# A change to a kernel

A Trainium2 kernel in Tile. Each change is traced through the code before it is run; then its result is given, and at the end why.

## The inputs

From the reference program:

~~~python
D_MODEL = 1024
BATCH = 1
SEQ = 256
DEPTH = 2
HEAD_DIM = 64
ROPE_THETA = 10000.0
RET_HEADS = 4
RET_DK = 64
RET_DV = 64
RET_CHUNK = 128
SWA_Q_HEADS = 6
SWA_KV_HEADS = 2
SWA_WINDOW = 128
SWA_BLOCK = 128
MLA_HEADS = 6
MLA_Q_RANK = 384
MLA_KV_RANK = 256
MLA_NOPE = 64
MLA_ROPE = 32
MLA_V = 64
MLA_BLOCK = 128
RET_W = RET_HEADS * RET_DV
SWA_W = SWA_Q_HEADS * HEAD_DIM
MLA_W = MLA_HEADS * MLA_V
D_MIX = RET_W + SWA_W + MLA_W
IN_SIZES = (
    RET_HEADS * RET_DK,
    RET_HEADS * RET_DK,
    RET_W,
    RET_W,
    SWA_Q_HEADS * HEAD_DIM,
    SWA_KV_HEADS * HEAD_DIM,
    SWA_KV_HEADS * HEAD_DIM,
    MLA_Q_RANK,
    MLA_KV_RANK,
    MLA_ROPE,
)
IN_COLS = sum(IN_SIZES)
N_EXPERTS = 16
N_GROUPS = 4
EXPERTS_PER_GROUP = N_EXPERTS // N_GROUPS
TOP_K = 2
D_EXPERT = 256
DEEPNORM_ALPHA = (2 * DEPTH) ** 0.25
DEEPNORM_BETA = (8 * DEPTH) ** -0.25
LN_EPS = 1e-5
RMS_EPS = 1e-6
NEG_INF = -1e30
kernel_name = "hymba_style_ret_swa_mla_grouped_moe_deepnorm"
def setup_inputs(seed: int = 0) -> dict:
    key = jax.random.key(seed)
    ks = jax.random.split(key, 20)
    f32 = jnp.float32
    nrm = lambda k, shape, s: jax.random.normal(k, shape, f32) * s
    return {
        "x": nrm(ks[0], (BATCH, SEQ, D_MODEL), 1.0),
        "w_in": nrm(ks[1], (DEPTH, D_MODEL, IN_COLS), D_MODEL ** -0.5),
        "ret_gn_w": 1.0 + nrm(ks[2], (DEPTH, RET_W), 0.02),
        "swa_sinks": nrm(ks[3], (DEPTH, SWA_Q_HEADS), 0.5),
        "mla_q_norm_w": 1.0 + nrm(ks[4], (DEPTH, MLA_Q_RANK), 0.02),
        "mla_kv_norm_w": 1.0 + nrm(ks[5], (DEPTH, MLA_KV_RANK), 0.02),
        "mla_w_uq": nrm(ks[6], (DEPTH, MLA_Q_RANK, MLA_HEADS * (MLA_NOPE + MLA_ROPE)), MLA_Q_RANK ** -0.5),
        "mla_w_ukv": nrm(ks[7], (DEPTH, MLA_KV_RANK, MLA_HEADS * (MLA_NOPE + MLA_V)), MLA_KV_RANK ** -0.5),
        "w_out": nrm(ks[8], (DEPTH, D_MIX, D_MODEL), DEEPNORM_BETA * D_MIX ** -0.5),
        "ln1_g": 1.0 + nrm(ks[9], (DEPTH, D_MODEL), 0.02),
        "ln1_b": nrm(ks[10], (DEPTH, D_MODEL), 0.02),
        "router_w": nrm(ks[11], (D_MODEL, N_EXPERTS), D_MODEL ** -0.5),
        "router_bias": nrm(ks[12], (N_EXPERTS,), 0.01),
        "exp_w_gate_up": nrm(ks[13], (DEPTH, N_EXPERTS, D_MODEL, 2 * D_EXPERT), D_MODEL ** -0.5),
        "exp_w_down": nrm(ks[14], (DEPTH, N_EXPERTS, D_EXPERT, D_MODEL), DEEPNORM_BETA * D_EXPERT ** -0.5),
        "ln2_g": 1.0 + nrm(ks[15], (DEPTH, D_MODEL), 0.02),
        "ln2_b": nrm(ks[16], (DEPTH, D_MODEL), 0.02),
    }
def setup_inputs(seed=0):
    import zlib
    import numpy as np
    out = dict(_drawn_inputs(seed))
    spreads = {}
    factors = {'ret_gn_w': 8.0, 'swa_sinks': 8.0, 'mla_q_norm_w': 6.004, 'mla_kv_norm_w': 5.941}
    for name, (base, spread) in spreads.items():
        noise = np.random.default_rng([zlib.crc32(name.encode()), seed]).standard_normal(out[name].shape)
        drawn = base * np.exp(spread * noise) if base else spread * noise
        out[name] = __import__('jax').numpy.asarray(drawn.astype(out[name].dtype))
    for name, factor in factors.items():
        out[name] = (out[name] * factor).astype(out[name].dtype)
    return out
~~~

## The kernel

This version passes the check below. Parts that the changes do not touch are left out, as marked.

~~~python
import math
from contextlib import ExitStack
import numpy as np
import concourse.bass as bass
import concourse.tile as tile
from concourse import mybir
from concourse._compat import with_exitstack
F32 = mybir.dt.float32
F32R = mybir.dt.float32r
BF = mybir.dt.bfloat16
I32 = mybir.dt.int32
AF = mybir.ActivationFunctionType
OP = mybir.AluOpType
AX = mybir.AxisListType
DEPTH, D, S, C = 2, 1024, 256, 2336
NE, F = 16, 256
ALPHA = (2 * DEPTH) ** 0.25
LN_EPS, RMS_EPS = 1e-5, 1e-6
NEG = -1e30
CAP = 32
BIG, PICK = 1e30, 2e30
MLA_SCALE = 96.0 ** -0.5
SWA_SCALE = 0.125
K_COSR, K_SINR, K_COSM, K_SINM, K_CM, K_WIN, K_SLOT, K_KEEP = 0, 128, 256, 320, 384, 640, 896, 928
K_TRI, K_DEC, K_ID, K_N = 928, 1056, 2080, 2208
# ... lines 26 to 28 left out
    def trig(d, oc, os):
        inv = f(10000.0) ** (-np.arange(0, d, 2, dtype=f) / f(d))
        for t in range(2):
            ang = (np.arange(128, dtype=f) + f(128 * t))[:, None] * inv.astype(f)[None, :]
            c, s = np.cos(ang).astype(f), np.sin(ang).astype(f)
            out[:, oc + t * d:oc + (t + 1) * d] = np.concatenate([c, c], 1)
            out[:, os + t * d:os + (t + 1) * d] = np.concatenate([-s, s], 1)
# ... lines 36 to 51 left out
class Arena:
    def __init__(self, n):
        self.segs = [[0, n, 0]]
        self.used = {}
        self.clock = 0
    def take(self, n, top=False):
        fit = [s for s in self.segs if s[1] >= n]
        if not fit:
            return None
        if top:
            s = max(fit, key=lambda s: s[0])
        else:
            low = [s for s in fit if s[0] < LOW]
            after = [s for s in low if s[0] >= self.clock]
            s = (after or low or [min(fit, key=lambda s: s[1])])[0]
            self.clock = s[0] + n
        if top:
            off = s[0] + s[1] - n
        else:
            off = s[0]
            s[0] += n
        s[1] -= n
        if s[1] == 0:
            self.segs.remove(s)
        self.used[off] = n
        return off
    def give(self, off):
        n = self.used.pop(off)
        self.segs.append([off, n, 0])
        self.segs.sort()
        out = []
        for s in self.segs:
            if out and out[-1][0] + out[-1][1] == s[0]:
                out[-1][1] += s[1]
            else:
                out.append(s)
        self.segs = out
class Buf:
    def __init__(self, nc, base, arena, n, name, top=False):
        self.off = arena.take(n, top)
        assert self.off is not None, (name, n, arena.segs)
        self.nc, self.base, self.arena, self.n, self.name, self.t = nc, base, arena, n, name, {}
    def whole(self, dt):
        if dt not in self.t:
            w = 2 if dt == BF else 1
            h = self.nc.alloc_sbuf_tensor_at(self.name + {F32: "", F32R: "_r", BF: "_b"}[dt], [128, self.n * w], dt,
                                             offset=self.base + 4 * self.off)
            self.t[dt] = h.ap()
        return self.t[dt]
    @property
    def ap(self):
        return self.whole(F32)
    def v(self, a=0, b=None, *dims, r=False):
        p = self.whole(F32R if r else F32)[:, a:self.n if b is None else b]
        if len(dims) == 2:
            p = p.rearrange("p (a b) -> p a b", b=dims[1])
        elif len(dims) == 3:
            p = p.rearrange("p (a b c) -> p a b c", b=dims[1], c=dims[2])
        return p
    def part(self, a, b, dt):
        if (a, b, dt) not in self.t:
            h = self.nc.alloc_sbuf_tensor_at(f"{self.name}_{a}_{b}_{dt.name}", [128, (b - a) * (2 if dt == BF else 1)], dt,
                                             offset=self.base + 4 * (self.off + a))
            self.t[a, b, dt] = h.ap()
        return self.t[a, b, dt]
    def free(self):
        self.arena.give(self.off)
    def split(self):
        self.sub = Arena(self.n)
        return self
def f_(ap):
    return ap.bitcast(F32)
def dram(ap, off, dims):
    return bass.AP(tensor=ap.tensor, offset=ap.offset + off, ap=[list(d) for d in dims])
ARENA = 53200
UNIT = 4096
LN1 = "aa", "dd"
SLG = "aa"
HC = "aa", "aa"
OC = 0
OS = 1
LN2 = (("dd", "dd"), ("dd", "dd")), (("dd", "dd"), ("dd", "dd"))
EP = 0
# ... lines 135 to 137 left out
YB = 2
SUBE = "pp", "pp"
SUBN = 1
SUBH = "aa"
EVE = "aaaaaaaa", "adadadad"
LAG = 2
AHEAD = 4
RE = "ppp", "ppp"
NU = 11
LOW = ARENA - NU * UNIT
LIM = (2, 5, 6, 7, 8)
IFH = 2
NYE = 2
@with_exitstack
def hybrid_decoder_kernel(ctx: ExitStack, tc: tile.TileContext, x, w_in, ret_gn_w, swa_sinks,
                          mla_q_norm_w, mla_kv_norm_w, mla_w_uq, mla_w_ukv, w_out, ln1_g, ln1_b,
                          router_w, router_bias, exp_w_gate_up, exp_w_down, ln2_g, ln2_b, const, out,
                          probe=None):
    nc = tc.nc
    psum = ctx.enter_context(tc.tile_pool(name="ps", bufs=1, space=bass.MemoryType.PSUM))
    base = (nc.sbuf_base + 31) // 32 * 32
    nc.alloc_sbuf_tensor("slab", [128, ARENA], F32)
    P = psum.tile([128, 8, 512], F32, name="psum")
    arena = Arena(ARENA)
    nb = [0]
    def alloc(n, name, top=None, within=None):
        if within is not None:
            nb[0] += 1
            return Buf(nc, base + 4 * within.off, within.sub, n, f"{name}_{nb[0]}", True)
        if top is None:
            top = n >= 4096
        nb[0] += 1
        return Buf(nc, base, arena, n, f"{name}_{nb[0]}", top)
    act, dve, pe, gp = nc.scalar, nc.vector, nc.tensor, nc.gpsimd
    def copy(e, o, i):
        return act.activation(o, i, AF.Copy) if e is act else e.tensor_copy(o, i)
    def behind(earlier, *later):
        for i in later:
            tc.add_manual_dep(i.ins, earlier.ins.name, mybir.DependencyInfo(mybir.DependencyClass.NoSync, mybir.DependencyReason.DATA),
                              reason="issue order")
    hb = [None]
    Xb = alloc(2048, "x")
    X = [Xb.part(1024 * t, 1024 * t + 1024, F32) for t in range(2)]
    KB = alloc(K_KEEP, "const")
    IDR = alloc(128, "ident")
# ... lines 183 to 185 left out
    for t in range(2):
        nc.sync.dma_start(X[t], dram(x, 128 * t * D, [[D, 128], [1, D]]))
        if t == 0:
            nc.sync.dma_start(ids.ap, const[:, K_ID:K_ID + 128])
    dve.tensor_copy(idr, ids.ap)
    ids.free()
    def kc(o, n):
        return KB.v(o, o + n)
    def w_src(key):
        kind, l, i = key
        if kind == "in":
            n, o, r = width(i), 0, []
            for c in range(4):
                o = 0
                for c0, m in i:
                    r.append((2 * n * c, 2 * n * c + 2 * n, (2, n), dram(w_in, (l * D + 256 * c) * C + c0, [[C, 128], [128 * C, 2], [1, m]]),
                              slice(o, o + m)))
                    o += m
            return r
        if kind == "u":
            return ([(576 * c, 576 * c + 576, (1, 576), dram(mla_w_uq, (l * 384 + 128 * c) * 576, [[576, 128], [0, 1], [1, 576]]))
                     for c in range(3)] +
                    [(1728 + 768 * c, 2496 + 768 * c, (1, 768),
                      dram(mla_w_ukv, (l * 256 + 128 * c) * 768, [[768, 128], [0, 1], [1, 768]])) for c in range(2)])
        if kind == "out":
            return [(1024 * c, 1024 * c + 1024, (2, 512),
                     dram(w_out, (l * D + 256 * c) * D + 512 * i, [[D, 128], [128 * D, 2], [1, 512]])) for c in OUT_ORDER]
        if kind == "gu":
            g, h = i
            o = (l * NE + 4 * g) * D * 2 * F + 256 * h * 2 * F
            return [(1024 * e, 1024 * e + 1024, (2, 512), dram(exp_w_gate_up, o + e * D * 512, [[512, 128], [128 * 512, 2], [1, 512]]))
                    for e in range(4)]
        g, j = i
        o = (l * NE + 4 * g) * F * D + 512 * j
        return [(2048 * f, 2048 * f + 2048, (4, 512), dram(exp_w_down, o + 128 * f * D, [[D, 128], [F * D, 4], [1, 512]]))
                for f in range(2)]
    B4, B3, B2, B0, B1 = ((2048, 288), (1536, 128)), ((1664, 384),), ((1024, 512),), ((0, 512),), ((512, 512),)
    def width(blk):
        return sum(n for _, n in blk)
    OUT_ORDER = (3, 2, 1, 0)
    stream = []
    for l in range(DEPTH):
        stream += [("in", l, B4), ("in", l, B3), ("u", l, 0), ("in", l, B2), ("in", l, B0), ("in", l, B1),
                   ("out", l, 0), ("out", l, 1)]
        stream += [("gu", l, (0, h)) for h in range(4)]
        for g in range(1, 4):
            stream += ([("gu", l, (g, h)) for h in range(2)] + [("dn", l, (g - 1, j)) for j in range(2)] +
                       [("gu", l, (g, h)) for h in range(2, 4)])
        stream += [("dn", l, (3, j)) for j in range(2)]
    stream.reverse()
    W = {}
    live = [0]
    limit = [2]
    def pump(n=None):
        if n is not None:
            limit[0] = n
        while stream and live[0] < limit[0] * UNIT:
            key = stream.pop()
            b = alloc(UNIT, "w", True)
            live[0] += b.n
            for a, z, dims, src, *cols in w_src(key):
                o = b.part(a, z, F32).rearrange("p (a b) -> p a b", b=dims[1])
                nc.sync.dma_start(o[:, :, cols[0]] if cols else o, src)
            W[key] = b
    def wfree(key):
        b = W.pop(key)
        live[0] -= b.n
        b.free()
        pump()
    pump(LIM[0])
# ... lines 256 to 268 left out
    def hchunk(n):
        i = hstep[0] % 4
        hstep[0] += 1
        return hb[0].v(1024 * i, 1024 * i + n, r=True)
    trb = alloc(64, "tri")
    acc_i = [0]
    mis_i = [0]
    def acc():
        acc_i[0] += 1
        return (acc_i[0] - 1) % 4
    def mis():
        mis_i[0] += 1
        return 4 + (mis_i[0] - 1) % 4
    def transpose(o, i, n=128):
        pe.transpose(o, i, ident[:n, :n] if n != 128 else ident)
    first = [None]
    def load(o, src, after=None):
        i = nc.scalar.dma_start(o, src)
        if after is not None:
            behind(after, i)
    def norm_rows(l, g, b, after=None):
        for j, src in enumerate((g, b)):
            o, i = gbA.part(1024 * j, 1024 * j + 1024, F32), dram(src, l * D, [[0, 128], [1, D]])
            if after is None:
                nc.sync.dma_start(o, i)
            else:
                load(o, i, after)
    SX, GT, SMB = alloc(72, "route2"), alloc(1024, "gt"), alloc(256, "sm")
    MKB = [alloc(8, "mk") for t in range(2)]
# ... lines 298 to 304 left out
    def stat(n):
        if st_i[0] + n > 256:
            st_i[0] = 0
        o = st_i[0]
        st_i[0] += n
        return st.v(o, o + n)
    def rstd(var, eps, n, scale=1.0):
        a, b = stat(n), stat(n)
        dve.tensor_scalar(a, var, scale, eps, op0=OP.mult, op1=OP.add)
        last_pow[0] = gp.tensor_tensor(b, a, mhalf[:, 0:n], op=OP.pow)
        return b
# ... lines 316 to 319 left out
    def ln_stats(t, j, z):
        last_stats[0] = dve.bn_stats(lnst[:, t, 6 * j:6 * j + 6], z)
    class LayerNorm:
        def __init__(self, t, src, how):
            self.t, self.src, self.how = t, src, how
            self.mv = stat(2)
            dve.bn_aggr(self.mv, lnst[:, t].rearrange("p (a b) -> p a b", b=6))
            self.rs = rstd(self.mv[:, 1:2], LN_EPS / ALPHA ** 2, 1)
            self.pow = last_pow[0]
            if "a" in how[0] + how[1]:
                self.nm = stat(1)
                dve.scalar_tensor_tensor(self.nm, self.mv[:, 0:1], -1.0, self.rs, op0=OP.mult, op1=OP.mult)
        def half(self, j):
            js = slice(512 * j, 512 * j + 512)
            return X[self.t][:, js], *(gbA.part(1024 * i, 1024 * i + 1024, F32)[:, js] for i in range(2))
        def first(self):
            for j in range(2):
                o, g, b = self.half(j)
                if self.how[j][0] == "a":
                    act.activation(o, self.src[j], AF.Identity, bias=self.nm, scale=self.rs)
                else:
                    self.firsts = dve.scalar_tensor_tensor(o, self.src[j], self.mv[:, 0:1], g, op0=OP.subtract, op1=OP.mult)
        def second(self, after=None, halves=(0, 1)):
            for j in halves:
                o, g, b = self.half(j)
                if self.how[j][0] == "a":
                    for e, y, op in zip(self.how[j][1:], (g, b), (OP.mult, OP.add)):
                        (gp if e == "p" else dve).tensor_tensor(o, o, y, op=op)
                else:
                    i = dve.scalar_tensor_tensor(o, o, self.rs, b, op0=OP.mult, op1=OP.add)
                    if after is not None:
                        behind(after, i)
                    self.seconds = i
    def norm_of(t):
        mv = stat(2)
        dve.bn_aggr(mv, lnst[:, t].rearrange("p (a b) -> p a b", b=6))
        rs = rstd(mv[:, 1:2], LN_EPS, 1)
        nm = stat(1)
        gp.tensor_scalar(nm, mv[:, 0:1], rs, -1.0, op0=OP.mult, op1=OP.mult)
        return mv, rs, nm
    def normalize(t, how, mv, rs, nm):
        for j in range(2):
            z = X[t][:, 512 * j:512 * j + 512]
            if how[j] == "a":
                act.activation(z, z, AF.Identity, bias=nm, scale=rs)
            else:
                dve.tensor_scalar(z, z, mv[:, 0:1], rs, op0=OP.subtract, op1=OP.mult)
# ... lines 367 to 383 left out
    def split_w(b, o, n, h=None, e=None, after=None):
        h = hchunk(n) if h is None else h
        w, wl = b.part(o, o + n, F32), b.part(o, o + n, F32R)
        first[0] = act.activation(h, w, AF.Copy)
        i = (e or dve).tensor_tensor(wl, w, f_(h), op=OP.subtract)
        if after is not None:
            behind(after, i)
        last_split[0] = i
        return h, wl
    last_split = [None]
    early = []
    def mm3(o, xh, xl, wh, wl, first, last):
        pe.matmul(o, xh, wh, start=first, stop=False)
        pe.matmul(o, xh, wl, start=False, stop=False)
        pe.matmul(o, xl, wh, start=False, stop=last)
    def rope(o, i, cos, sin, nh, d):
        h = d // 2
        t2 = alloc(nh * d, "rope")
        tv = t2.v(0, None, nh, d)
        cb = cos[:, None, :].to_broadcast([128, nh, d])
        for s in range(2):
            dve.tensor_mul(tv[:, :, s * h:s * h + h], i[:, :, h - s * h:d - s * h],
                           sin[:, None, s * h:s * h + h].to_broadcast([128, nh, h]))
        dve.tensor_mul(o, i, cb)
        gp.tensor_tensor(o, o, tv, op=OP.add)
        t2.free()
    def mixers(l):
        if hb[0] is None:
            hb[0] = alloc(4096, "h")
        XHL = alloc(4096, "xT")
        XH, XL = XHL.v(0, 2048, 8, 256, r=True), XHL.v(2048, 4096, 8, 256, r=True)
# ... lines 415 to 422 left out
            def products(t, k):
                h, lo = hs[k // 2]
                wh, wl = (y[:, (k % 2) * n:(k % 2 + 1) * n] for y in (h, lo))
                mm3(P[:, banks[t], :n], XH[:, k, 128 * t:128 * t + 128], XL[:, k, 128 * t:128 * t + 128], wh, wl, k == 0, k == 7)
# ... lines 427 to 453 left out
        def rms(t, p, n, dst):
            junk = alloc(n, "junk")
            ss = stat(1)
            act.activation(junk.ap, p, AF.Square, accum_out=ss)
            rs = rstd(ss, RMS_EPS, 1, 1.0 / n)
            act.activation(dst, p, AF.Copy, scale=rs)
            junk.free()
        SV = alloc(256, "sv")
        sv = SV.v(0, None, 2, 128)
        CKV = alloc(512, "ckv")
        ckv = CKV.v(0, None, 2, 256)
        KPE = alloc(64, "kpe")
        kpe = KPE.v(0, None, 2, 32)
        def ev4(t, p):
            rms(t, p[:, 0:256], 256, ckv[:, t])
            copy(dve, sv[:, t], p[:, 288:416])
            rope(kpe[:, t:t + 1], p[:, 256:288][:, None, :], kc(K_COSM + 32 * t, 32), kc(K_SINM + 32 * t, 32), 1, 32)
        def ev3(c, p):
            g = gq[:, c:c + 1]
            act.activation(cqH[:, c], p, AF.Copy, scale=g)
            dve.scalar_tensor_tensor(cqL[:, c], p, g, f_(cqH[:, c]), op0=OP.mult, op1=OP.subtract)
            act.activation(sq[:, c], p, AF.Square)
# ... lines 476 to 489 left out
        FRONT = alloc(4096, "front").split()
        CT = alloc(2560, "cT", within=FRONT)
        cqH, cqL = CT.v(0, 768, 3, 256, r=True), CT.v(768, 1536, 3, 256, r=True)
        ckH, ckL = CT.v(1536, 2048, 2, 256, r=True), CT.v(2048, 2560, 2, 256, r=True)
        Q = alloc(1152, "mq", within=FRONT)
# ... lines 495 to 505 left out
        LAT = alloc(4096, "latent").split()
        KT = alloc(1536, "kT", within=LAT)
# ... lines 508 to 522 left out
        SQT = alloc(768, "sqT")
        sqT = SQT.v(0, None, 3, 256)
        kvv = zpad.v(0, None, 4, 256)
        def ev2(c, p):
            if c < 3:
                copy(act if c % 2 else dve, sqT[:, c], p)
                return
            for kv in range(2):
                for u in range(2):
                    copy(act if u else dve, kvv[64 * u:64 * u + 64, 2 * kv + u], p[64 * kv:64 * kv + 64])
        project_T(B2, ev2)
        wu = W[("u", l, 0)]
        V = alloc(768, "mv", within=LAT)
# ... lines 536 to 568 left out
        QT = alloc(1536, "qT", within=LAT)
# ... lines 570 to 577 left out
        MIX = alloc(4096, "mixT")
# ... lines 579 to 619 left out
        def latent(pr):
            banks = [mis(), mis()]
            for u in range(2):
                h, b = 2 * pr + u, banks[u]
                pe.matmul(P[:, b, 0:128], qT[:96, h, 0:128], kT[:96, h, 0:128], start=True, stop=True)
                pe.matmul(P[:, b, 128:384], qT[:96, h, 128:256], kT[:96, h, :], start=True, stop=True)
            attend(5 + pr, [P[:, b, 0:128] for b in banks], [P[:, b, 128:384] for b in banks], banks, kc(K_CM, 256), MLA_SCALE,
                   lambda u, t: v[:, t, 2 * pr + u, :])
        def window(pr):
            banks = [mis(), mis()]
            kvs = [(2 * pr + u) // 3 for u in range(2)]
            for t in range(2):
                n = 128 * (t + 1)
                kk = kvv[:, 2 * kvs[0]:2 * kvs[0] + 2, 0:n] if kvs[0] == kvs[1] else kvv[:, 0:4:3, 0:n]
                pe.matmul(P[:, banks[t], 0:2 * n], sqT[:, pr, 128 * t:128 * t + 128], kk, start=True, stop=True)
            attend(2 + pr, [P[:, banks[0], 128 * u:128 * u + 128] for u in range(2)],
                   [P[:, banks[1], 256 * u:256 * u + 256] for u in range(2)], banks, kc(K_WIN, 256), SWA_SCALE,
                   lambda u, t: sv[:, t, 64 * kvs[u]:64 * kvs[u] + 64], 2 * pr)
# ... lines 638 to 649 left out
        RQK = alloc(1024, "rqk")
        rqk = RQK.v(0, None, 2, 512)
        def ev0(t, p):
            rope(rqk[:, t].rearrange("p (h d) -> p h d", d=64), p.rearrange("p (h d) -> p h d", d=64),
                 kc(K_COSR + 64 * t, 64), kc(K_SINR + 64 * t, 64), 8, 64)
# ... lines 655 to 659 left out
        RV = alloc(512, "rv")
        rv = RV.v(0, None, 2, 256)
        RG = alloc(512, "rg")
        rg = RG.v(0, None, 2, 256)
        def ev1(t, p):
            copy(act, rv[:, t], p[:, 0:256])
            th = alloc(256, "tanh")
            act.activation(th.ap, p[:, 256:512], AF.Tanh, scale=0.5)
            dve.scalar_tensor_tensor(th.ap, th.ap, 1.0, p[:, 256:512], op0=OP.add, op1=OP.mult)
            dve.scalar_tensor_tensor(rg[:, t], th.ap, 0.5, gnb.ap, op0=OP.mult, op1=OP.mult)
            th.free()
        DEC = alloc(1024, "dec")
# ... lines 672 to 675 left out
        RKT = alloc(512, "rkT")
# ... lines 677 to 687 left out
        RO = alloc(512, "ro")
        ro = RO.v(0, None, 2, 256)
        ATs = []
        for pr in range(2):
            AT = alloc(768, "AT")
# ... lines 693 to 732 left out
        R = Routing(l)
        R.guard = guard
        order = (6, 7, 5, 4, 2, 3, 0, 1)
        hs = {}
        def split_out(j, n):
            c = OUT_ORDER[n]
            h, lo = split_w(W[("out", l, j)], 1024 * c, 1024,
                            hb2.part(3072 - 1024 * n, 4096 - 1024 * n, F32R) if j else hb[0].v(1024 * n, 1024 * n + 1024, r=True))
            for i in range(2):
                hs[j, 2 * c + i] = h[:, 512 * i:512 * i + 512], lo[:, 512 * i:512 * i + 512]
        def outp(t, j, part):
            bk = 2 * t + j
            for k in order[4 * part:4 * part + 4]:
                mm3(P[:, bk, :], mH[:, k, 128 * t:128 * t + 128], mL[:, k, 128 * t:128 * t + 128],
                    hs[j, k][0], hs[j, k][1], k == order[0], k == order[-1])
        def residue(t, j):
            z = X[t][:, 512 * j:512 * j + 512]
            dve.scalar_tensor_tensor(z, z, ALPHA, P[:, 2 * t + j, :], op0=OP.mult, op1=OP.add)
            ln_stats(t, j, z)
# ... lines 752 to 770 left out
        R.xg = alloc(4096, "xg")
# ... lines 772 to 787 left out
        R.YEB = alloc(4096, "ye")
        limit[0] = LIM[4]
        wfree(("out", l, 1))
        return R
    class Routing:
        def __init__(self, l):
# ... lines 794 to 798 left out
            self.OHb = alloc(1024, "oh", within=self.unit)
            self.oh = self.OHb.v(0, None, 2, 512, r=True)
            self.XH = [alloc(1024, "x1H", within=self.unit) for t in range(2)]
            self.TH = [alloc(256, "th", within=self.unit) for t in range(2)]
            self.ATS = [alloc(256, "aT", within=self.unit) for t in range(2)]
            self.XT = alloc(512, "x1T")
            self.x1 = [[self.XH[t].whole(F32R), Xb.part(1024 * t, 1024 * t + 1024, F32R)] for t in range(2)]
            self.SM = [SMB.v(128 * t, 128 * t + 128) for t in range(2)]
            self.MK = [y.whole(BF) for y in MKB]
# ... lines 808 to 812 left out
        def bank(self, banks=None):
            if banks:
                self.bk = list(banks)
            self.bk.append(self.bk.pop(0))
            return self.bk[-1]
        def turn(self, t, j):
            self.x1T = self.XT.v(0, None, 4, 128)
            b = 2 + j if t else 4 + j
            for a in range(4):
                transpose(P[:, b, 128 * a:128 * a + 128], X[t][:, 512 * j + 128 * a:512 * j + 128 * a + 128])
            copy(act if HC[t][j] == "a" else dve, self.x1T, P[:, b].rearrange("p (a b) -> p a b", b=128))
        def products(self, t, j):
            for k in range(4 * j, 4 * j + 4):
                pe.matmul(P[:, 0 if t else 6, 0:16], self.x1T[:, k - 4 * j], rwg[:, k, 0:16], start=k == 0, stop=k == 7)
        def choose(self, t):
            m = self.SM[t]
# ... lines 829 to 842 left out
            gv, mb = m[:, 56:68], m[:, 68:92]
            dve.tensor_reduce(gv[:, 0:4], pr6, axis=AX.X, op=OP.max)
            t8 = m[:, 92:100]
            dve.max(t8, gv[:, 0:11])
            g2, m2 = m[:, 32:43], m[:, 32:54]
            dve.match_replace(g2, t8, gv[:, 0:11], PICK)
            dve.scalar_tensor_tensor(mb[:, 0:16].rearrange("p (g a) -> p g a", a=4),
                                     g2[:, 0:4][:, :, None].to_broadcast([128, 4, 4]), BIG, b4, op0=OP.subtract, op1=OP.min)
            u8 = m[:, 100:108]
            dve.max(u8, mb[:, 0:22])
            dve.match_replace(m2, u8, mb[:, 0:22], PICK)
            dve.tensor_scalar(self.MK[t], m2[:, 0:16], PICK, None, op0=OP.is_equal)
            self.norm = mv, rs, nm
        def rank(self, t):
            oh, mk = self.oh, self.MK[t]
            sc = self.SM[t][:, 0:16]
            mv, rs, nm = self.norm
            b = 2 if t else 7
            pe.matmul(P[:, b, 0:16], trib, mk, start=True, stop=True)
            q = self.qs[:, 16 * t:16 * t + 16]
            dve.scalar_tensor_tensor(q, P[:, b, 0:16], 1.0, mk, op0=OP.add, op1=OP.mult)
            dve.tensor_tensor(oh[:, t].rearrange("p (e s) -> p e s", s=CAP),
                              q[:, :, None].to_broadcast([128, 16, CAP]),
                              kc(K_SLOT, CAP)[:, None, :].to_broadcast([128, 16, CAP]), op=OP.is_equal)
            ssum = stat(1)
            gate = self.gate(t)
            dve.scalar_tensor_tensor(gate, sc, 1.0, mk, op0=OP.mult, op1=OP.mult, accum_out=ssum)
            dve.reciprocal(ssum, ssum)
            dve.tensor_scalar(gate, gate, ssum, None, op0=OP.mult)
            dve.scalar_tensor_tensor(self.gex[:, t], q, float(CAP), gate, op0=OP.is_gt, op1=OP.mult)
            normalize(t, LN1[t], mv, rs, nm)
            x1 = self.x1[t]
            for j in range(2):
                jj = slice(512 * j, 512 * j + 512)
                copy(gp if SUBH[t] == "p" else act, x1[0][:, jj], X[t][:, jj])
                (gp if SUBE[t][j] == "p" else dve).tensor_tensor(x1[1][:, jj], X[t][:, jj], f_(x1[0][:, jj]), op=OP.subtract)
        def gate(self, t):
            return self.SM[t][:, 112:128]
        def slots(self, t):
            oh = self.oh
            b = self.bank()
            for g in range(4):
                pe.matmul(P[:, b, 4 * g:4 * g + 4], f_(oh[:, t, 128 * g:128 * g + 128]), self.gate(t)[:, 4 * g:4 * g + 4],
                          start=True, stop=True)
            for e in range(4):
                q = slice(32 * e, 32 * e + 32)
                act.activation(self.gsp[q, t], P[q, b, e:16:4], AF.Copy, scale=0.5 / ALPHA)
            b = self.bank()
            for g in range(4):
                transpose(P[:, b, 128 * g:128 * g + 128], f_(oh[:, t, 128 * g:128 * g + 128]))
            copy(act if SLG[t] == "a" else dve, self.gt[:, t], P[:, b])
        def gather(self, i, t, ks, banks=None):
            if 0 in ks:
                self.bk = banks or ([0, 1, 2, 3] if t else [1, 5, 6, 7])
            xg = self.gathered(t, 8, 256)
            x1 = self.x1[t]
            for k in ks:
                b = self.bank()
                for p in range(2):
                    pe.matmul(P[:, b, 0:256], x1[p][:, 128 * k:128 * k + 128], self.oh[:, t, 256 * i:256 * i + 256],
                              start=p == 0, stop=p == 1)
                g, c = par.v(5 + k, 6 + k), par.v(13 + k, 14 + k)
                if EVE[i or t][k] == "a":
                    act.activation(xg[:, k], P[:, b, 0:256], AF.Identity, scale=g, bias=c)
                else:
                    dve.tensor_scalar(xg[:, k], P[:, b, 0:256], g, c, op0=OP.mult, op1=OP.add)
        def gathered(self, t, *dims):
            p = self.xg.part(2048 * t, 2048 * t + 2048, F32)
            if len(dims) == 2:
                return p.rearrange("p (a b) -> p a b", b=dims[1])
            return p.rearrange("p (a b c) -> p a b c", b=dims[1], c=dims[2])
        def restore(self, t):
            h, lo = self.x1[t]
            e = [gp if y == "p" else dve for y in RE[t]]
            e[0].tensor_tensor(X[t], f_(lo), f_(h), op=OP.add)
            e[1].tensor_tensor(X[t], X[t], gbA.part(0, 1024, F32), op=OP.mult)
            e[2].tensor_tensor(X[t], X[t], gbA.part(1024, 2048, F32), op=OP.add)
    def experts(R):
        l = R.l
        xg = [R.gathered(t, 8, 8, 32) for t in range(2)]
        YE = {(t, j): [R.YEB.part(1024 * (2 * t + j) + 512 * i, 1024 * (2 * t + j) + 512 * i + 512, F32R) for i in range(2)]
              for t in range(2) for j in range(2)}
        def gate_up(g, t, h):
            w = [W[("gu", l, (g, h))].part(1024 * e, 1024 * e + 1024, F32) for e in range(4)]
            for k in range(2):
                for e in range(4):
                    pe.matmul(P[32 * e:32 * e + 32, 4 + t, :], xg[t][:, 2 * h + k, 4 * (g % 2) + e], w[e][:, 512 * k:512 * k + 512],
                              start=h == 0 and k == 0, stop=h == 3 and k == 1, skip_group_check=True)
            if t:
                wfree(("gu", l, (g, h)))
            if h == 3:
                th = R.TH[t].ap
                act.activation(th, P[:, 4 + t, 0:256], AF.Tanh, scale=0.5)
                dve.scalar_tensor_tensor(th, th, 1.0, P[:, 4 + t, 0:256], op0=OP.add, op1=OP.mult)
                dve.scalar_tensor_tensor(th, th, R.gsp[:, t, g:g + 1], P[:, 4 + t, 256:512], op0=OP.mult, op1=OP.mult)
        def turn(t, b):
            for f in range(2):
                transpose(P[:, b, 128 * f:128 * f + 128], R.TH[t].v(128 * f, 128 * f + 128))
            copy(act, R.ATS[t].ap, P[:, b, 0:256])
        def down(g, t, j, b):
            w = [W[("dn", l, (g, j))].part(2048 * f, 2048 * f + 2048, F32) for f in range(2)]
            for f in range(2):
                for e in range(4):
                    pe.matmul(P[32 * e:32 * e + 32, b, :], R.ATS[t].v(128 * f + 32 * e, 128 * f + 32 * e + 32),
                              w[f][:, 512 * e:512 * e + 512], start=f == 0, stop=f == 1, skip_group_check=True)
            ys = YE[t, j]
            act.activation(ys[0], P[:, b, :], AF.Copy)
            last_ye[0] = dve.tensor_sub(ys[1], P[:, b, :], f_(ys[0]))
            if t:
                wfree(("dn", l, (g, j)))
        def combine(g, t, j):
            for i in range(2):
                pe.matmul(P[:, 2 * t + j, :], R.gt[:, t, 128 * g:128 * g + 128], YE[t, j][i],
                          start=g == 0 and i == 0, stop=g == 3 and i == 1, skip_group_check=True)
        def parts(t, j):
            z = X[t][:, 512 * j:512 * j + 512]
            hl = [(R.XH[j].part(512 * i, 512 * i + 512, F32R) if t else
                   gbA.part(1024 * j + 512 * i, 1024 * j + 512 * i + 512, F32R)) for i in range(2)]
            act.activation(hl[0], z, AF.Copy)
            dve.tensor_sub(hl[1], z, f_(hl[0]))
            return hl
        def residual(t, j, hl):
            for y in hl:
                pe.matmul(P[:, 2 * t + j, :], idr, y, start=False, stop=False, skip_group_check=True)
        gate_up(0, 0, 0)
        gate_up(0, 0, 1)
        gate_up(0, 0, 2)
        R.slots(0)
        R.rank(1)
        qm, qmx = stat(1), stat(1)
        dve.tensor_reduce(qm, R.qs, axis=AX.X, op=OP.max)
        gate_up(0, 0, 3)
        R.gather(0, 1, range(8))
        b = R.bank()
        transpose(P[0:1, b, 0:128], qm)
        dve.tensor_reduce(qmx[0:1], P[0:1, b, 0:128], axis=AX.X, op=OP.max)
        qi = stat(1).bitcast(I32)
        dve.tensor_copy(qi[0:1], qmx[0:1])
        R.slots(1)
        for h in range(4):
            gate_up(0, 1, h)
        def downs(g, t):
            for j in range(2):
                down(g, t, j, 6 + j)
        for g in range(1, 4):
            if g == 3:
                ovf = nc.values_load(qi[0:1, 0:1])
                with tc.If(ovf > CAP):
                    overflow(l, R.gex, OV)
                hl = {(t, j): parts(t, j) for t in range(2) for j in range(2)}
            gate_up(g, 0, 0)
            gate_up(g, 0, 1)
            if g == 2:
                R.gather(1, 1, range(8), [6, 7])
                R.OHb.free()
                OV = alloc(1024, "ov", within=R.unit)
                for t in range(2):
                    R.restore(t)
            for t in range(2):
                turn(t, 6 + t)
            if g > 1:
                for t in range(2):
                    for j in range(2):
                        combine(g - 2, t, j)
            if g == 3:
                for t in range(2):
                    for j in range(2):
                        residual(t, j, hl[t, j])
                norm_rows(l, ln2_g, ln2_b)
            gate_up(g, 1, 0)
            downs(g - 1, 0)
            gate_up(g, 0, 2)
            if g < 3:
                downs(g - 1, 1)
            gate_up(g, 1, 1)
            gate_up(g, 0, 3)
            if g == 1:
                R.gather(1, 0, range(8), [0, 1, 2, 3])
            gate_up(g, 1, 2)
            gate_up(g, 1, 3)
        downs(2, 1)
        R.xg.free()
        for t in range(2):
            turn(t, 4 + t)
        for t in range(2):
            for j in range(2):
                combine(2, t, j)
        def finish(j, t):
            down(3, t, j, 4 + j if t else 6 + j)
            combine(3, t, j)
            ln_stats(t, j, P[:, 2 * t + j, :])
        def norm(t):
            return LayerNorm(t, [P[:, 2 * t + i, :] for i in range(2)], LN2[l][t])
        last = l + 1 == DEPTH
        def ahead(m, e, after=None):
            if not last:
                if hb[0] is None:
                    hb[0] = alloc(4096, "h")
                n = 2 * width(B4)
                for i in range(m):
                    early.append(split_w(W["in", l + 1, B4], n * len(early), n, None, e, after))
        for t in range(2):
            finish(0, t)
        ahead(E0, dve)
        finish(1, 0)
        n0 = norm(0)
        n0.first()
        if not last:
            n0.second(halves=(0,))
            ahead(E1, gp, n0.pow)
        finish(1, 1)
        if last:
            i = last_stats[0]
        else:
            behind(n0.seconds, last_ye[0])
            n0.second(last_ye[0], halves=(1,))
        n1 = norm(1)
        if not last and E1:
            behind(last_split[0], n1.pow)
        if last:
# ... lines 1063 to 1067 left out
        R.guard.__exit__(None, None, None)
        R.YEB.free()
        R.unit.free()
        acc_i[0] = 0
    def overflow(l, gex, weights):
        x1T = gbA.part(0, 1024, F32).rearrange("p (k c) -> p k c", c=128)
        w, wd = (weights.part(512 * i, 512 * i + 512, F32) for i in range(2))
        th, a_, at = (gbA.part(1024 + 256 * i, 1280 + 256 * i, F32) for i in range(3))
        for t in range(2):
            for g in range(2):
                for a in range(4):
                    transpose(P[:, 6, 128 * a:128 * a + 128], X[t][:, 128 * (4 * g + a):128 * (4 * g + a) + 128])
                copy(act, x1T[:, 4 * g:4 * g + 4], P[:, 6].rearrange("p (a b) -> p a b", b=128))
            for e in range(NE):
                for k in range(8):
                    nc.sync.dma_start(w, dram(exp_w_gate_up, ((l * NE + e) * D + 128 * k) * 512, [[512, 128], [1, 512]]))
                    pe.matmul(P[:, 6, :], x1T[:, k], w, start=k == 0, stop=k == 7)
                act.activation(th, P[:, 6, 0:256], AF.Tanh, scale=0.5)
                dve.scalar_tensor_tensor(th, th, 1.0, P[:, 6, 0:256], op0=OP.add, op1=OP.mult)
                dve.scalar_tensor_tensor(a_, th, 0.5 / ALPHA, P[:, 6, 256:512], op0=OP.mult, op1=OP.mult)
                dve.tensor_scalar(a_, a_, gex[:, t, e:e + 1], None, op0=OP.mult)
                for f in range(2):
                    transpose(P[:, 7, 128 * f:128 * f + 128], a_[:, 128 * f:128 * f + 128])
                copy(act, at, P[:, 7, 0:256])
                for f in range(2):
                    for j in range(2):
                        nc.sync.dma_start(wd, dram(exp_w_down, ((l * NE + e) * F + 128 * f) * D + 512 * j,
                                                      [[D, 128], [1, 512]]))
                        pe.matmul(P[:, 2 * t + j, :], at[:, 128 * f:128 * f + 128], wd, start=False, stop=False,
                                  skip_group_check=True)
    trib = trb.whole(BF)
    for t in range(2):
        for c in (60, 84):
            dve.memset(SMB.v(128 * t + c, 128 * t + c + 8), BIG)
    for l in range(DEPTH):
        R = mixers(l)
        if probe is not None and probe(tc, nc, l, "mix", X, out):
            return
        experts(R)
        if probe is not None and probe(tc, nc, l, "moe", X, out):
            return
    for t in range(2):
        for j in range(2):
            nc.sync.dma_start(dram(out, 128 * t * D + 512 * j, [[D, 128], [1, 512]]), X[t][:, 512 * j:512 * j + 512])
_INS = ["x", "w_in", "ret_gn_w", "swa_sinks", "mla_q_norm_w", "mla_kv_norm_w", "mla_w_uq", "mla_w_ukv", "w_out",
        "ln1_g", "ln1_b", "router_w", "router_bias", "exp_w_gate_up", "exp_w_down", "ln2_g", "ln2_b"]
def kernel(**inputs):
    import concourse.bacc as _bacc
# ... lines 1116 to 1118 left out
    for name in _INS:
        a = np.ascontiguousarray(inputs[name])
        arrays[f"in_{name}_dram"] = a
        args.append(nc.dram_tensor(f"in_{name}_dram", a.shape, mybir.dt.from_np(a.dtype), kind="ExternalInput").ap())
    arrays["in_const_dram"] = constants()
    args.append(nc.dram_tensor("in_const_dram", (128, K_N), F32, kind="ExternalInput").ap())
    o = nc.dram_tensor("out_0_dram", (1, S, D), F32, kind="ExternalOutput").ap()
# ... lines 1126 to 1130 left out
~~~

## The check

Each version is built for the chip and then run in the instruction-level simulator with its race detector on. The run must end, and the outputs must be finite and agree with the reference within bounds. A version can fail by a data race, a semaphore race, a deadlock, NaN or inf, wrong values, a read of memory that it has not written, or a refusal by the build. The simulator fills memory that was never written with NaN and refuses most reads of bytes that still belong to an earlier tile. Tile gives a tile its slot at its first write; tiles of one tag take their slots in the order in which the code first writes them, while other ready work may be reordered; a deadlock over slots is found when the kernel is built.

## Change 1, to the kernel above

~~~diff
--- before.py
+++ after.py
@@ -59,7 +59,7 @@
         if not fit:
             return None
         if top:
-            s = max(fit, key=lambda s: s[0])
+            s = max(fit, key=lambda s: (s[1] == n, s[0]))
         else:
             low = [s for s in fit if s[0] < LOW]
             after = [s for s in low if s[0] >= self.clock]
@@ -211,14 +211,12 @@
             return [(1024 * c, 1024 * c + 1024, (2, 512),
                      dram(w_out, (l * D + 256 * c) * D + 512 * i, [[D, 128], [128 * D, 2], [1, 512]])) for c in OUT_ORDER]
         if kind == "gu":
-            g, h = i
-            o = (l * NE + 4 * g) * D * 2 * F + 256 * h * 2 * F
-            return [(1024 * e, 1024 * e + 1024, (2, 512), dram(exp_w_gate_up, o + e * D * 512, [[512, 128], [128 * 512, 2], [1, 512]]))
-                    for e in range(4)]
-        g, j = i
+            g, k = i
+            o = (l * NE + 4 * g) * D * 2 * F + 128 * k * 2 * F
+            return [(0, 2048, (4, 512), dram(exp_w_gate_up, o, [[512, 128], [D * 512, 4], [1, 512]]))]
+        g, j, f = i
         o = (l * NE + 4 * g) * F * D + 512 * j
-        return [(2048 * f, 2048 * f + 2048, (4, 512), dram(exp_w_down, o + 128 * f * D, [[D, 128], [F * D, 4], [1, 512]]))
-                for f in range(2)]
+        return [(0, 2048, (4, 512), dram(exp_w_down, o + 128 * f * D, [[D, 128], [F * D, 4], [1, 512]]))]
     B4, B3, B2, B0, B1 = ((2048, 288), (1536, 128)), ((1664, 384),), ((1024, 512),), ((0, 512),), ((512, 512),)
     def width(blk):
         return sum(n for _, n in blk)
@@ -227,11 +225,13 @@
     for l in range(DEPTH):
         stream += [("in", l, B4), ("in", l, B3), ("u", l, 0), ("in", l, B2), ("in", l, B0), ("in", l, B1),
                    ("out", l, 0), ("out", l, 1)]
-        stream += [("gu", l, (0, h)) for h in range(4)]
+        stream += [("gu", l, (0, k)) for k in range(8)]
         for g in range(1, 4):
-            stream += ([("gu", l, (g, h)) for h in range(2)] + [("dn", l, (g - 1, j)) for j in range(2)] +
-                       [("gu", l, (g, h)) for h in range(2, 4)])
-        stream += [("dn", l, (3, j)) for j in range(2)]
+            stream += [("gu", l, (g, k)) for k in range(2)] + [("dn", l, (g - 1, 0, f)) for f in range(2)]
+            late = [("dn", l, (g - 1, 1, f)) for f in range(2)]
+            stream += [("gu", l, (g, k)) for k in range(2, 4)] + (late if g < 3 else [])
+            stream += [("gu", l, (g, k)) for k in range(4, 8)] + (late if g == 3 else [])
+        stream += [("dn", l, (3, j, f)) for j in range(2) for f in range(2)]
     stream.reverse()
     W = {}
     live = [0]
@@ -239,9 +239,12 @@
     def pump(n=None):
         if n is not None:
             limit[0] = n
-        while stream and live[0] < limit[0] * UNIT:
+        while stream:
+            n = UNIT // 2 if stream[-1][0] in ("gu", "dn") else UNIT
+            if live[0] + n > limit[0] * UNIT or not any(s[1] >= n for s in arena.segs):
+                break
             key = stream.pop()
-            b = alloc(UNIT, "w", True)
+            b = alloc(n, "w", True)
             live[0] += b.n
             for a, z, dims, src, *cols in w_src(key):
                 o = b.part(a, z, F32).rearrange("p (a b) -> p a b", b=dims[1])
@@ -922,15 +925,15 @@
         xg = [R.gathered(t, 8, 8, 32) for t in range(2)]
         YE = {(t, j): [R.YEB.part(1024 * (2 * t + j) + 512 * i, 1024 * (2 * t + j) + 512 * i + 512, F32R) for i in range(2)]
               for t in range(2) for j in range(2)}
-        def gate_up(g, t, h):
-            w = [W[("gu", l, (g, h))].part(1024 * e, 1024 * e + 1024, F32) for e in range(4)]
-            for k in range(2):
+        def gate_up(g, t, *ks):
+            for k in ks:
+                w = W[("gu", l, (g, k))].ap
                 for e in range(4):
-                    pe.matmul(P[32 * e:32 * e + 32, 4 + t, :], xg[t][:, 2 * h + k, 4 * (g % 2) + e], w[e][:, 512 * k:512 * k + 512],
-                              start=h == 0 and k == 0, stop=h == 3 and k == 1, skip_group_check=True)
-            if t:
-                wfree(("gu", l, (g, h)))
-            if h == 3:
+                    pe.matmul(P[32 * e:32 * e + 32, 4 + t, :], xg[t][:, k, 4 * (g % 2) + e], w[:, 512 * e:512 * e + 512],
+                              start=k == 0, stop=k == 7, skip_group_check=True)
+                if t:
+                    wfree(("gu", l, (g, k)))
+            if 7 in ks:
                 th = R.TH[t].ap
                 act.activation(th, P[:, 4 + t, 0:256], AF.Tanh, scale=0.5)
                 dve.scalar_tensor_tensor(th, th, 1.0, P[:, 4 + t, 0:256], op0=OP.add, op1=OP.mult)
@@ -940,16 +943,16 @@
                 transpose(P[:, b, 128 * f:128 * f + 128], R.TH[t].v(128 * f, 128 * f + 128))
             copy(act, R.ATS[t].ap, P[:, b, 0:256])
         def down(g, t, j, b):
-            w = [W[("dn", l, (g, j))].part(2048 * f, 2048 * f + 2048, F32) for f in range(2)]
             for f in range(2):
+                w = W[("dn", l, (g, j, f))].ap
                 for e in range(4):
                     pe.matmul(P[32 * e:32 * e + 32, b, :], R.ATS[t].v(128 * f + 32 * e, 128 * f + 32 * e + 32),
-                              w[f][:, 512 * e:512 * e + 512], start=f == 0, stop=f == 1, skip_group_check=True)
+                              w[:, 512 * e:512 * e + 512], start=f == 0, stop=f == 1, skip_group_check=True)
+                if t:
+                    wfree(("dn", l, (g, j, f)))
             ys = YE[t, j]
             act.activation(ys[0], P[:, b, :], AF.Copy)
             last_ye[0] = dve.tensor_sub(ys[1], P[:, b, :], f_(ys[0]))
-            if t:
-                wfree(("dn", l, (g, j)))
         def combine(g, t, j):
             for i in range(2):
                 pe.matmul(P[:, 2 * t + j, :], R.gt[:, t, 128 * g:128 * g + 128], YE[t, j][i],
@@ -964,14 +967,12 @@
         def residual(t, j, hl):
             for y in hl:
                 pe.matmul(P[:, 2 * t + j, :], idr, y, start=False, stop=False, skip_group_check=True)
-        gate_up(0, 0, 0)
-        gate_up(0, 0, 1)
-        gate_up(0, 0, 2)
+        gate_up(0, 0, *range(6))
         R.slots(0)
         R.rank(1)
         qm, qmx = stat(1), stat(1)
         dve.tensor_reduce(qm, R.qs, axis=AX.X, op=OP.max)
-        gate_up(0, 0, 3)
+        gate_up(0, 0, 6, 7)
         R.gather(0, 1, range(8))
         b = R.bank()
         transpose(P[0:1, b, 0:128], qm)
@@ -979,19 +980,21 @@
         qi = stat(1).bitcast(I32)
         dve.tensor_copy(qi[0:1], qmx[0:1])
         R.slots(1)
-        for h in range(4):
-            gate_up(0, 1, h)
-        def downs(g, t):
-            for j in range(2):
-                down(g, t, j, 6 + j)
+        gate_up(0, 1, *range(8))
+        def both(g, *ks):
+            for k in ks:
+                for t in range(2):
+                    gate_up(g, t, k)
+        def downs(g, j):
+            for t in range(2):
+                down(g, t, j, 6 + t)
         for g in range(1, 4):
             if g == 3:
                 ovf = nc.values_load(qi[0:1, 0:1])
                 with tc.If(ovf > CAP):
                     overflow(l, R.gex, OV)
                 hl = {(t, j): parts(t, j) for t in range(2) for j in range(2)}
-            gate_up(g, 0, 0)
-            gate_up(g, 0, 1)
+            gate_up(g, 0, 0, 1)
             if g == 2:
                 R.gather(1, 1, range(8), [6, 7])
                 R.OHb.free()
@@ -1009,26 +1012,26 @@
                     for j in range(2):
                         residual(t, j, hl[t, j])
                 norm_rows(l, ln2_g, ln2_b)
-            gate_up(g, 1, 0)
+            gate_up(g, 1, 0, 1)
             downs(g - 1, 0)
-            gate_up(g, 0, 2)
+            both(g, 2, 3)
             if g < 3:
                 downs(g - 1, 1)
-            gate_up(g, 1, 1)
-            gate_up(g, 0, 3)
+            both(g, 4, 5)
             if g == 1:
+                gate_up(1, 0, 6, 7)
                 R.gather(1, 0, range(8), [0, 1, 2, 3])
-            gate_up(g, 1, 2)
-            gate_up(g, 1, 3)
+                gate_up(1, 1, 6, 7)
+            else:
+                both(g, 6, 7)
+        R.xg.free()
         downs(2, 1)
-        R.xg.free()
         for t in range(2):
             turn(t, 4 + t)
-        for t in range(2):
-            for j in range(2):
+        for j in range(2):
+            for t in range(2):
                 combine(2, t, j)
-        def finish(j, t):
-            down(3, t, j, 4 + j if t else 6 + j)
+        def finish(t, j):
             combine(3, t, j)
             ln_stats(t, j, P[:, 2 * t + j, :])
         def norm(t):
@@ -1041,15 +1044,19 @@
                 n = 2 * width(B4)
                 for i in range(m):
                     early.append(split_w(W["in", l + 1, B4], n * len(early), n, None, e, after))
-        for t in range(2):
-            finish(0, t)
+        down(3, 0, 0, 6)
+        down(3, 0, 1, 7)
+        down(3, 1, 0, 4)
+        finish(0, 0)
+        finish(0, 1)
         ahead(E0, dve)
-        finish(1, 0)
         n0 = norm(0)
         n0.first()
         if not last:
             n0.second(halves=(0,))
             ahead(E1, gp, n0.pow)
+        down(3, 1, 1, 5)
+        finish(1, 0)
         finish(1, 1)
         if last:
             i = last_stats[0]
~~~

### Trace

1. The hunks, in order.
- `Arena.take`: top allocations now prefer an exact-fit free segment, then the highest.
- `w_src`: "gu" becomes one DMA per (g, k) and "dn" one per (g, j, f), each 2048 words shaped (4, 512).
- `stream`: 8 "gu" and 4 "dn" keys per group, in a new order.
- `pump`: half units for "gu"/"dn", a new limit test and a free-segment test.
- `gate_up`: loops over k, reads `W[...].ap`, frees per k, epilogue when `7 in ks`. Banks 4+t.
- `down`: per-f weights through `.ap`, freed inside the f loop.
- Group 0 calls regrouped. `downs(g, j)` loops over t with bank 6+t. `both` is new.
- `R.xg.free()` moves ahead of `downs(2, 1)`. The `combine(2, ...)` loops are swapped.
- Tail: `finish(t, j)` loses its `down`. The four downs are explicit, on banks 6, 7, 4, 5.

2. Do the DRAM patterns deliver the same weights? For "gu", the offset is (l·16+4g)·1024·512 + 128k·512, with partition step 512, expert step `D * 512` count 4, and 512 columns. Column block e therefore holds rows 128k..128k+127 of expert 4g+e. The old row was 256h+128k, indexed by `xg[t][:, 2 * h + k]`, which is now `xg[t][:, k]`. For l=1, g=3, k=7, e=3 the last row is 1023 of expert 31 in the flat count, in bounds. The "dn" pattern is the old one per f, placed at offset 0. Both are fp32 to fp32 on `nc.sync`, so no cast is involved.

3. Is `.ap` the tensor the DMA wrote? The DMA writes `b.part(0, 2048, F32)`, named `w_N_0_2048_...` and cached under key (0, 2048, F32). The matmul reads `whole(F32)`, a second tensor named `w_N`, at `base + 4 * off`, shape [128, 2048]. The bytes, shape and dtype are equal, but the names differ. The old code read weights through `part` with the DMA's own key. Nothing writes `w_N` under that name. If ordering or the initialisation check went by name, the first `gate_up` matmul would race or be refused.
The printed code tests this. `split_w` writes `wl = b.part(o, o + n, F32R)` over bytes it reads as `b.part(o, o + n, F32)`. `rank` writes `x1[1]`, which is `Xb.part(..., F32R)`, over `X[t]`. These need write-after-read order across names on different engines. Arena reuse also places new names on bytes that may still be in use, with no manual edge for that. So order must follow addresses.
A write under one name does appear to matter to later reads under another: `restore` reads `f_(lo)` and rewrites `X[t]` before `X[t]` is read again. That rewrite is also required by the arithmetic, since X holds only the low part. A printed read under a different name from the writer would settle the point. `KB.v`, `R.TH[t].ap`/`.v` and `R.ATS[t].ap`/`.v` all resolve to `whole(F32)`, so they are same-name. `gbA.part(1024*j, ...)` is written and read under one key, and `xg.part(2048*t, ...)` likewise. `YE` uses one key. `XH[t].whole(F32R)` is read through `f_`, a bitcast of the same handle. In the printed code every read goes through the writer's handle, and `part` carries a cache whose effect is exactly that.

4. Following step 3 to the first read. `gate_up(0, 0, 0)` reads `w_N[:, 0:512]`. The last writer of those bytes is `w_N_0_2048_float32`. The check refuses most reads of bytes that still belong to an earlier tile, and here the bytes belong to a tensor other than the one named in the read. For the simulator this has the same form as a new arena buffer read before its first write. The Trainium skill does not say how this check treats aliased names. The consistent same-handle discipline, with `f_` used as a bitcast in place of a second F32 tensor, points to refusal. `down` has the same pattern later.

5. Is every key in `W` when it is used? After `limit[0] = LIM[4]` the limit is 32768 words, or 16 halves. Group 0 at t=0 needs k=0..7 live with none freed, which is 16384 words and within the limit. A missing 2048-word segment would break out of `pump` and raise a KeyError at build. NU = 11 units are set aside, and `xg`, `YEB` and `unit` take about 3, leaving about 8 units or 16 halves. The exact total cannot be formed because lines 733 to 787 are partly left out. For g=1 the use order is gu0, gu1, dn(0,0,·), gu2, gu3, dn(0,1,·), gu4..7, which matches the stream. For g=3 the late keys follow gu7 and `downs(2, 1)` follows the loop, also matching. The tail holds all four dn(3) halves at once.

6. Are frees placed after the last use? `wfree` fires only at t=1. In each call sequence t=0 comes first: `both`, `downs`, `gate_up(1, 0, 6, 7)` before `gate_up(1, 1, 6, 7)`, `down(3, 0, 0)` before `down(3, 1, 0)`, and `down(3, 0, 1)` before `down(3, 1, 1)`. `R.xg.free()` follows `both(3, 6, 7)`, the last read of `xg`. No key is popped early.

7. Gathers against `xg` reads. `gather(1, 0)` overwrites `xg[0]` after `gate_up(1, 0, 6, 7)`, the last group-1 read at t=0. `gather(1, 1)` at g=2 precedes `gate_up(2, 1, 0, 1)` and follows all group-1 reads at t=1. Banks 0 to 3 are free at g=1, because `combine(0)` starts at g=2.

8. TH, ATS, YE. The epilogue of group g writes TH after the `turn` of group g−1, earlier in the same trip. ATS is read by `downs(g-1, ·)` before the next `turn`. For g=3, `downs(2, 1)` precedes the final `turn`. `combine(2, ·)` reads all four YE before `down(3, ·)` rewrites them. Each `finish(t, j)` follows its `down(3, t, j)`.

9. PSUM groups. Gate-up uses banks 4 and 5, one quadrant per e, with `start` at k=0. The Trainium skill, PSUM — Partial Sum Buffer, states that a start clears bits only in its bank and written quadrants, so interleaving t across two banks is harmless. Banks 6 and 7 alternate among downs, turns and gathers, each evacuated in program order. The tail uses banks 4 and 5 after the final `turn` copies.

10. Tail statistics. `norm(0)` follows both `ln_stats(0, ·)`. `behind(n0.seconds, last_ye[0])` places the subtraction of `down(3, 1, 1)` after the first half's second pass, then half 1 after it. Both edges agree with program order, so no cycle forms. `ahead(E0)` needs `W["in", l + 1, B4]`, a 4096-word segment. Freed `xg` supplies one, and the exact-fit key keeps halves from splitting whole units where a 2048 hole exists. The key is next in the stream once dn(3) is loaded.

11. Weighing. Values, frees and banks check out. A missing key at build is possible but the counts in steps 5 and 10 leave room. The outstanding fault is the read through `W[...].ap` of bytes written under the `part` name, met at the first `gate_up` of layer 0 on every schedule. The forecast is a refused read of memory belonging to another tile. A pass remains plausible if ownership is judged purely by address.

Verdict before the run: it reads memory that it has not written, or goes out of bounds (chance of passing: 42 in 100).

### Result

The version read memory that it had not written, or went out of bounds.

~~~text
RuntimeError: Attempt to read data for sbuf tensor w_51_1408 (id: 189) accessed memory that's potentially conflicting with
  - w_51_0_2048_float32_637 (line 113, id: 94)
~~~

## Trying a fix

Steps 3, 4 and 11 found it. The refused read names w_51_1408, the `whole(F32)` handle behind `.ap`; the conflicting owner is w_51_0_2048_float32_637, the DMA's handle from `part(0, 2048, F32)`. Both weight reads, in `gate_up` and in `down`, need the DMA's cached handle.

~~~diff
--- before.py
+++ after.py
@@ -928,5 +928,5 @@
         def gate_up(g, t, *ks):
             for k in ks:
-                w = W[("gu", l, (g, k))].ap
+                w = W[("gu", l, (g, k))].part(0, 2048, F32)
                 for e in range(4):
                     pe.matmul(P[32 * e:32 * e + 32, 4 + t, :], xg[t][:, k, 4 * (g % 2) + e], w[:, 512 * e:512 * e + 512],
@@ -945,5 +945,5 @@
         def down(g, t, j, b):
             for f in range(2):
-                w = W[("dn", l, (g, j, f))].ap
+                w = W[("dn", l, (g, j, f))].part(0, 2048, F32)
                 for e in range(4):
                     pe.matmul(P[32 * e:32 * e + 32, b, :], R.ATS[t].v(128 * f + 32 * e, 128 * f + 32 * e + 32),
~~~

`part` caches by (0, 2048, F32), so each matmul now reads the very tensor that the DMA wrote, with the same [128, 2048] shape and column slices. No space, bank or key changes. The failure came at a simulated read, so the allocations and `W` lookups probably already succeeded at build. What remains is a second fault hidden behind the first read, such as a race on reused arena bytes or a wrong order in the tail; the trace's order checks make that less likely. Chance of passing: 83 in 100.

The patched version passed the check.

The run confirms that the two weight reads were the fault and that nothing hidden behind them fails the check; it did not test either hunk alone, and the patched version was not run on a chip. The patch cures the refused read: writer and reader share one tensor. The bytes read are the same as before. It takes back no part of the change except the accessor of the two reads.

## Why change 1 failed

The rule comes from the message and the check: most reads under one tensor are refused while the bytes belong to another. Before the change, weight reads used `part` with the DMA's own key, so the cache `self.t` returned the written tensor. Address, shape and dtype were already equal, so a chip is harmed only if the matmul lacked a wait on the DMA, or a later write of those bytes lacked a wait on the matmul.

The trace in hindsight. Steps 3 and 4 decided it. The result settles step 11's doubt: ownership goes by tensor, not by address alone.

Step 3 says too much in "every read goes through the writer's handle". `turn` reads `X[t]` after `residue` writes it, which fits, but `outp` reads `mH` and `mL`, whose writers are left out, so "every" was not shown; for `KB` the writer is left out too.

Step 3's "order must follow addresses" holds for arena reuse: Tile treats tensors that `alloc_sbuf_tensor_at` placed on shared bytes under different names as aliases and orders their accesses like overlapping accesses to one tensor. That is about order and does not settle whether the simulator accepts a read under a name that is never written, such as `w_51_1408`. Step 3 is wrong to take `split_w` and `rank` as a test of it: there the subtraction reads the copy that the other engine made from those bytes, so that data dependence already orders the copy's read before the overwrite. Steps 5 and 10 rested on left-out allocations; the patched version keeps that code and builds.

To carry over. Where a buffer class can create several named tensors over the same SBUF bytes, a change to how a buffer is read must be checked against the accessor and key that wrote it. Equal address, shape and dtype do not satisfy the simulator's ownership check.
